# A change to a kernel

A Trainium2 kernel in raw Bass. Each change is traced through the code before it is run; then its result is given, and at the end why.

## The inputs

From the reference program:

~~~python
D_MODEL = 2048
BATCH = 1
SEQ = 1024
DEPTH = 1
DEC_BATCH = 8
DEC_SEQ = 8
PAST_LEN = 1024
PAGE_SIZE = 128
HEAD_DIM = 128
DIL_PAIRS = ((128, 1), (512, 4), (2048, 16))
N_GROUPS_A = len(DIL_PAIRS)
HEADS_PER_GROUP_A = 4
N_QH_A = N_GROUPS_A * HEADS_PER_GROUP_A
N_KVH_A = HEADS_PER_GROUP_A
WIDTH_A = HEADS_PER_GROUP_A * HEAD_DIM
WINDOW_MAX = 2048
N_QH_B = 8
N_KVH_B = 2
WIDTH_B = N_QH_B * HEAD_DIM
N_IDX_HEADS = 4
IDX_DIM = 64
TOPK_MAX = 256
BLOCK = 128
ROPE_THETA = 10000.0
EPS = 1e-6
SPLIT_SIZES = (N_QH_A * HEAD_DIM, N_KVH_A * HEAD_DIM, N_KVH_A * HEAD_DIM, WIDTH_A,
               N_QH_B * HEAD_DIM, N_KVH_B * HEAD_DIM, N_KVH_B * HEAD_DIM, WIDTH_B,
               N_IDX_HEADS * IDX_DIM, IDX_DIM, N_IDX_HEADS, D_MODEL, D_MODEL)
D_IN = sum(SPLIT_SIZES)
kernel_name = 'hybrid_dilated_dsa_gated_decode_step'
_drawn_inputs = setup_inputs
def setup_inputs(seed: int = 0) -> dict:
    key = jax.random.key(seed)
    ks = jax.random.split(key, 20)
    n_pages = PAST_LEN // PAGE_SIZE
    n_pool = (5 * DEC_BATCH * n_pages + 3) // 4
    win_buf = min(WINDOW_MAX, PAST_LEN)
    def nrm(k, shape, s=1.0):
        return s * jax.random.normal(k, shape, jnp.float32)
    page_table = jax.random.permutation(ks[7], n_pool)[: DEC_BATCH * n_pages].reshape(DEC_BATCH, n_pages).astype(jnp.int32)
    return {
        'x_prompt': nrm(ks[0], (BATCH, SEQ, D_MODEL)),
        'x_sample': nrm(ks[1], (DEC_BATCH, DEC_SEQ, D_MODEL)),
        'cache_win_k': nrm(ks[2], (DEPTH, DEC_BATCH, win_buf, N_KVH_A, HEAD_DIM)),
        'cache_win_v': nrm(ks[3], (DEPTH, DEC_BATCH, win_buf, N_KVH_A, HEAD_DIM)),
        'cache_k': nrm(ks[4], (DEPTH, n_pool, PAGE_SIZE, N_KVH_B, HEAD_DIM)),
        'cache_v': nrm(ks[5], (DEPTH, n_pool, PAGE_SIZE, N_KVH_B, HEAD_DIM)),
        'cache_idx_k': nrm(ks[6], (DEPTH, n_pool, PAGE_SIZE, IDX_DIM)),
        'page_table': page_table,
        'c_prompt': nrm(ks[8], (BATCH, D_MODEL)),
        'c_sample': nrm(ks[9], (DEC_BATCH, D_MODEL)),
        'g_norm': 1.0 + nrm(ks[10], (DEPTH, D_MODEL), 0.02),
        'w_ada': nrm(ks[11], (DEPTH, D_MODEL, 3 * D_MODEL), D_MODEL ** -0.5),
        'b_ada': nrm(ks[12], (DEPTH, 3 * D_MODEL), 0.02),
        'w_in': nrm(ks[13], (DEPTH, D_MODEL, D_IN), D_MODEL ** -0.5),
        'w_pa': nrm(ks[14], (DEPTH, WIDTH_A, D_MODEL), WIDTH_A ** -0.5),
        'w_pb': nrm(ks[15], (DEPTH, WIDTH_B, D_MODEL), WIDTH_B ** -0.5),
        'w_out': nrm(ks[16], (DEPTH, D_MODEL, D_MODEL), D_MODEL ** -0.5),
        'g_final': 1.0 + nrm(ks[17], (D_MODEL,), 0.02),
    }
def setup_inputs(seed=0):
    import zlib
    import numpy as np
    out = dict(_drawn_inputs(seed))
    spreads = {}
    factors = {'g_norm': 3.166, 'g_final': 2.826}
    for name, (base, spread) in spreads.items():
        noise = np.random.default_rng([zlib.crc32(name.encode()), seed]).standard_normal(out[name].shape)
        drawn = base * np.exp(spread * noise) if base else spread * noise
        out[name] = __import__('jax').numpy.asarray(drawn.astype(out[name].dtype))
    for name, factor in factors.items():
        out[name] = (out[name] * factor).astype(out[name].dtype)
    return out
~~~

## The kernel

This version passes the check below. Parts that the changes do not touch are left out, as marked.

~~~python
from contextlib import ExitStack
import numpy as np
import concourse.bass as bass
from concourse import mybir
F32 = mybir.dt.float32
F32R = mybir.dt.float32r
BF16 = mybir.dt.bfloat16
I32 = mybir.dt.int32
ALU = mybir.AluOpType
ACT = mybir.ActivationFunctionType
AX = mybir.AxisListType.X
P = 128
D = 2048
KT = D // P
SEQ = 1024
NB, NT = 8, 8
SMP = NB * NT
TOK = SEQ + SMP
QT = SEQ // P
TT = QT + 1
PAST = 1024
PAGES = PAST // P
POOL_PAGES = 80
HD = 128
HA, HB, KVB, GRP = 4, 8, 2, 3
IH, ID = 4, 64
# ... lines 27 to 31 left out
CHUNKS = ((0, 384), (384, 736), (736, 1088))
# ... lines 33 to 35 left out
N_IDX = 3
N_MAIN = 44
N_GATE = 32
COL_QI, COL_KI, COL_G = 5632, 5888, 5956
T_QA, T_KA, T_VA, T_ZA = N_IDX, N_IDX + 12, N_IDX + 16, N_IDX + 20
T_QB, T_KB, T_VB, T_ZB = N_IDX + 24, N_IDX + 32, N_IDX + 34, N_IDX + 36
T_G = N_IDX + N_MAIN
N_PROJ = T_G + N_GATE
ADA_C = 256
# ... lines 45 to 47 left out
def shape_tables():
    pos = np.concatenate([np.arange(SEQ), np.tile(PAST + np.arange(NT), NB)]).astype(np.float32)
    def rot(dim):
        half = dim // 2
# ... lines 52 to 66 left out
    rows = np.arange(P)
# ... lines 68 to 97 left out
def need(eng, sem, value):
    if not (isinstance(value, int) and value <= 0):
        eng.wait_ge(sem, value)
def decode_step(nc, ins, outs, scr):
    ctx = ExitStack()
    with ctx:
        base = (nc.sbuf_base + 63) // 64 * 64
        def at(name, shape, dt, off):
            return nc.alloc_sbuf_tensor_at(name, shape, dt, offset=base + off)
        def sem(name):
            return ctx.enter_context(nc.semaphore(name))
        banks = ctx.enter_context(nc.psum_tensor("banks", [P, 8, 512], F32))
# ... lines 110 to 119 left out
        H_HI, H_LO = 4352, 4352 + KT * TOK * 4
        h_hi = at("h_hi", [P, KT, TOK], F32R, H_HI)
        h_lo = at("h_lo", [P, KT, TOK], F32R, H_LO)
        xn_t = at("xn_t", [P, KT, TOK], F32, H_LO)
        W0 = H_LO + KT * TOK * 4
        w_hi = at("w_hi", [P, 2, KT, P], F32R, W0)
        w_lo = at("w_lo", [P, 2, KT, P], F32R, W0 + 16384)
        w_raw = at("w_raw", [P, KT, P], F32, W0 + 32768)
        rot_cos = at("rot_cos", [P, TOK], F32, W0 + 40960)
        rot_sin = at("rot_sin", [P, TOK], F32, W0 + 45312)
        col = at("col", [P, 2, TOK], F32, W0 + 49664)
        rot_a = at("rot_a", [P, 2, 384], F32, W0 + 58368)
        rot_b = at("rot_b", [P, 2, 384], F32, W0 + 61440)
        gate_w = at("gate_w", [P, KT, P], F32, W0 + 40960)
        c_late = at("c_late", [P, KT, 32], F32, W0 + 58368)
        gate_r = at("gate_r", [P, P], F32, W0 + 60416)
        fold_late = at("fold_late", [P, 9], F32, W0 + 60928)
        work = at("work", [P, TOK], F32, W0 + 64512)
        best8 = at("best8", [P, 8], F32, W0 + 68864)
# ... lines 139 to 144 stand in the diff
        diag = at("diag", [P, P], F32, W0 + 37280)
        mask_i = at("mask_i", [P, SMP], F32, W0 + 37792)
        qi_own = at("qi_own", [P, IH, NB // 2, 32], F32, W0 + 38400)
        relu_s = at("relu_s", [P, 2, TOK], F32, W0 + 40960)
        qi_t = at("qi_t", [P, 2, TOK], F32, W0 + 49664)
        ki_two = at("ki_two", [P, TOK], F32, W0 + 64512)
        pages_n = at("pages_n", [1, NB * PAGES], I32, 4064)
        x_in = at("x_in", [P, 2, D], F32, W0)
        x_sq = at("x_sq", [P, D], F32, W0 + 16384)
        c_rows = at("c_rows", [9, D], F32, W0 + 24576)
        c_silu = at("c_silu", [9, D], F32, W0 + 32768)
        bada_r = at("bada_r", [48, P], F32, W0 + 40960)
        gn_r = at("gn_r", [KT, P], F32, W0 + 41472)
        c_pad = at("c_pad", [P, KT, 32], F32, W0 + 67136)
# ... lines 159 to 185 left out
        w_landed = sem("w_landed")
        w_hi_set = sem("w_hi_set")
        w_lo_set = sem("w_lo_set")
        chunk_done = sem("chunk_done")
        chunk_free = sem("chunk_free")
# ... lines 191 to 201 left out
        score_done = sem("score_done")
        relu_set = sem("relu_set")
        acc_step = sem("acc_step")
        acc_set = sem("acc_set")
        acc_stored = [sem(f"acc_stored{i}") for i in range(2)]
# ... lines 207 to 210 left out
        x_tiles = [(ins["x_prompt"][0, t * P:(t + 1) * P, :], P) for t in range(QT)]
        x_tiles.append((ins["x_sample"].rearrange("b t d -> (b t) d"), SMP))
        w_in = ins["w_in"][0]
        w_ada = ins["w_ada"][0]
        def load_tile(sp, t, src, width=P):
# ... lines 216 to 234 stand in the diff
                    nc.tensor.matmul(dst, w_hi[:, par, k, 0:width], h_lo[:, k, a:b], start=False, stop=False)
# ... lines 236 to 241 stand in the diff
            for k in part:
                pe.wait_ge(lo_set, k + 1)
                for c, (a, b) in enumerate(CHUNKS):
                    dst = banks[:, IDX_BANKS[t][c], 0:b - a]
                    nc.tensor.matmul(dst, w_hi[:, t, k, :], h_hi[:, k, a:b], start=(k == 0), stop=False)
                    nc.tensor.matmul(dst, w_hi[:, t, k, :], h_lo[:, k, a:b], start=False, stop=False)
                    mm = nc.tensor.matmul(dst, w_lo[:, t, k, :], h_hi[:, k, a:b], start=False, stop=(k == KT - 1))
                    if k == KT - 1:
                        mm.then_inc(chunk_done, 1)
        def third_products(pe):
            t, width = 2, ID + IH
            pe.wait_ge(w_lo_set, t + 1)
            for c, (a, b) in enumerate(CHUNKS):
                need(pe, chunk_free, c)
                for k in range(KT):
# ... lines 257 to 259 left out
                    mm = nc.tensor.matmul(dst, w_lo[:, 0, k, 0:width], h_hi[:, k, a:b], start=False,
                                          stop=(k == KT - 1))
                mm.then_inc(chunk_done, 1)
        def leave_index(dve, t):
            rows, half = min(IDX_SRC[t][1], P) // ID * ID, ID // 2
            for c, (a, b) in enumerate(CHUNKS):
                n, s, bank = b - a, (t + c) % 2, IDX_BANKS[t][c]
                need(dve, rot_set, 3 * t + c - 1)
                dve.wait_ge(chunk_done, 3 * t + c + 1)
# ... lines 269 to 274 left out
                nc.vector.tensor_tensor(rot_a[0:rows, s, 0:n], banks[0:rows, bank, 0:n], rot_cos[0:rows, a:b],
                                        ALU.mult).then_inc(chunk_free, 1)
                dve.wait_ge(chunk_free, 3 * t + c + 1)
# ... lines 278 to 282 left out
        def last_products(pe, t, par, b0, part):
            for x in part:
                k = LAST_ORDER[x]
                for c, (a, b) in enumerate(CHUNKS):
                    if x == 0 and b0 == 0:
                        pe.wait_ge(chunk_free, 3 * t + c - 2)
                    dst = banks[:, b0 + c, 0:b - a]
                    nc.tensor.matmul(dst, w_hi[:, par, k, :], h_hi[:, k, a:b], start=(x == 0), stop=False)
                    nc.tensor.matmul(dst, w_hi[:, par, k, :], h_lo[:, k, a:b], start=False, stop=False)
                    mm = nc.tensor.matmul(dst, w_lo[:, par, k, :], h_hi[:, k, a:b], start=False, stop=(x == KT - 1))
                    if x == KT - 1:
                        mm.then_inc(chunk_done, 1)
            return mm
        def leave_act(act, t, par, earlier, func, b0=0):
            need(act, col_stored[par], 16 * earlier)
            for c, (a, b) in enumerate(CHUNKS):
# ... lines 299 to 305 stand in the diff
                need(dve, rot_set, rotated + c - 1)
# ... lines 307 to 318 stand in the diff
                                        ALU.add).then_inc(rot_set, 1)
                if between:
                    between(dve)
        def conditioned(dst, c, w, n):
            for m in range(KT // 4):
                for j in range(4):
                    mm = nc.tensor.matmul(dst[32 * j:32 * j + 32, 0:n], c[:, 4 * m + j, :], w[:, 4 * m + j, :],
                                          start=(m == 0), stop=(m == KT // 4 - 1), skip_group_check=True)
            return mm
        def folded(dst, rows, pick, n):
            for m in range(n // P):
                mm = nc.tensor.matmul(dst[:, m * 9:m * 9 + 9], rows[:, m * P:(m + 1) * P], pick[:], start=True, stop=True)
            return mm
        IDX_SRC = [(w_in[:, COL_QI:COL_QI + P], P), (w_in[:, COL_QI + P:COL_QI + 2 * P], P),
                   (w_in[:, COL_KI:COL_KI + ID + IH], ID + IH)]
        RUNS = [(T_QA, 4, "rot", True), (T_QA + 8, 4, "rot", True), (T_VA, 2, ACT.Copy, False),
                (T_ZA, 2, ACT.Silu, False), (T_QB, 5, "rot", False), (T_VB, 1, ACT.Copy, False),
                (T_ZB, 4, ACT.Silu, True), *[(T_G + 8 * n, 4, ACT.Sigmoid, True) for n in range(4)]]
# ... lines 337 to 346 stand in the diff
        HIDDEN = 4 * TT
        A0 = H_HI
        k_t = at("k_t", [P, HA + KVB, TOK], F32, A0)
        VW = (HA + KVB) * HD
        v_tok = at("v_tok", [P, TT, VW], F32, A0 + 26112)
        q_tile = [at(f"q_tile{i}", [P, GRP * HA + HB, P], F32, A0 + off) for i, off in enumerate((53760, 76288))]
        o_tok = [at(f"o_tok{i}", [P, (HA + HB) * HD], F32, A0 + off) for i, off in enumerate((64000, 86528))]
        o_t = [at(f"o_t{i}", [P, HA + HB, P], F32, A0 + off) for i, off in enumerate((70144, 120320))]
        keep_f = at("keep_f", [P, SEQ], F32, A0 + 92672)
        p_buf = [at(f"p_buf{i}", [P, 15 * P], F32, A0 + off) for i, off in enumerate((96768, 104448, 196992))]
        p_t = at("p_t", [P, 2, SEQ], F32, A0 + 112128)
        mask_b = at("mask_b", [P, 15 * P], BF16, A0 + 126464)
        keep_b = at("keep_b", [P, 2, SEQ], BF16, A0 + 130304)
# ... lines 360 to 405 left out
        T_BANK, O_BANK = 6, 7
# ... lines 407 to 424 left out
        def columns_stored(eng):
            eng.wait_ge(col_stored[0], 16 * ((N_PROJ - N_IDX) // 2))
            eng.wait_ge(col_stored[1], 16 * ((N_PROJ - N_IDX) // 2))
        def store_keys_values(sp):
            sp.wait_ge(kv_act, 2 * TT)
            sp.wait_ge(kv_dve, 3 * TT)
            for src, cols, big, small in ((k_tok, (0, 512), "win_k_prompt", "win_k_sample"),
# ... lines 432 to 438 left out
                sp.dma_start(flat_rows(outs[small]), src[0:SMP, QT, a:b]).then_inc(kv_stored, 16)
        def sp_attention(sp):
# ... lines 441 to 454 left out
            for x, (a, b) in enumerate(KV_PARTS):
                sp.dma_start(kiT[:, a:b], proj[2, 0:ID, a:b]).then_inc(kv_landed[x], 16)
            load_queries(0)
            columns_stored(sp)
            sp.wait_ge(mask_stored, 16 * len(PICKS))
# ... lines 460 to 465 left out
            for i in range(QT):
# ... lines 467 to 471 left out
                if i >= 2:
                    need(sp, keep_cast, i - 2)
                    sp.dma_start(keep_f[:, 0:(i + 1) * P], scr["keep"][i - 2][:, 0:(i + 1) * P]).then_inc(keep_landed, 16)
# ... lines 475 to 483 left out
            sp.wait_ge(s_done, PER * (QT - 1))
            sp.wait_ge(att_stored[0], 16 * QT // 2)
# ... lines 486 to 488 left out
        def act_attention(act):
            nc.scalar.activation(ssum[:, 15:16], epst[:], ACT.Exp)
            for t in range(TT):
                rows = ROWS_OF(t)
                act.wait_ge(kv_turned, t + 1)
                b0 = 4 * (t % 2)
                nc.scalar.copy(k_tok[0:rows, t, 0:HA * HD], banks[0:rows, b0, :]).then_inc(kv_act, 1)
                nc.scalar.copy(v_tok[0:rows, t, 0:HA * HD], banks[0:rows, b0 + 1, :]).then_inc(kv_act, 1)
# ... lines 497 to 541 left out
        def dve_attention(dve):
            for t in range(TT):
                rows = ROWS_OF(t)
                dve.wait_ge(kv_turned, t + 1)
                b0 = 4 * (t % 2) + 2
                nc.vector.tensor_copy(k_tok[0:rows, t, 512:768], banks[0:rows, b0, 0:256]).then_inc(kv_dve, 1)
                nc.vector.tensor_copy(v_tok[0:rows, t, 512:768], banks[0:rows, b0, 256:512]).then_inc(kv_dve, 1)
                nc.vector.tensor_copy(ki_tok[0:rows, t, :], banks[0:rows, b0 + 1, 0:ID]).then_inc(kv_dve, 1)
            dve.wait_ge(mask_cast, 1)
            for n in range(last_step):
# ... lines 552 to 585 left out
                if 0 <= m < NJ:
# ... lines 587 to 593 left out
                    c0 = (h if kind == "A" else HA + h) * HD
# ... lines 595 to 597 left out
        def pe_attention(pe):
            pe.wait_ge(chunk_free, 3 * (N_PROJ - 1))
            for t in range(TT):
                rows = ROWS_OF(t)
                if t == 1:
                    pe.wait_ge(chunk_free, 3 * N_PROJ)
# ... lines 604 to 607 left out
                b0 = 4 * (t % 2)
# ... lines 609 to 613 left out
                if t == 0:
                    pe.wait_ge(chunk_free, 3 * (N_PROJ - 1) + 1)
# ... lines 616 to 620 left out
            def pieces(start, width):
# ... lines 622 to 626 left out
            def scores(n):
# ... lines 628 to 638 left out
                for lhs, kh, key0, width, mask in strips:
                    for a, b in pieces(at_col, width):
                        dst = banks[:, s_bank(n) + a // 512, a % 512:a % 512 + b - a]
                        mm = nc.tensor.matmul(dst, lhs, k_t[:, kh, key0 + a - at_col:key0 + b - at_col], start=True,
# ... lines 643 to 645 left out
                        if mask is not None:
                            mm = nc.tensor.matmul(dst, identb[:], mask[:, a - at_col:b - at_col], start=False, stop=True)
                        else:
                            mm = nc.tensor.matmul(dst[:, width - P:width], identb[:], mask_b[:, 14 * P:15 * P],
                                                  start=False, stop=True)
                    at_col += width
                mm.then_inc(s_done, 1)
# ... lines 653 to 664 left out
            def values(n):
# ... lines 666 to 669 left out
                c0 = h * HD if kind == "A" else (HA + h // (HB // KVB)) * HD
                for b in range(blocks_of(n)):
                    mm = nc.tensor.matmul(banks[:, O_BANK, 0:HD], p_t[:, n % 2, b * P:(b + 1) * P],
                                          v_tok[:, b, c0:c0 + HD], start=(b == 0), stop=(b == blocks_of(n) - 1))
                mm.then_inc(pv_done, 1)
# ... lines 675 to 697 left out
        TA = NKA // P
# ... lines 699 to 813 left out
        def sp_sample(sp):
# ... lines 815 to 818 left out
            sp.wait_ge(att_stored[0], 16 * QT // 2)
            sp.wait_ge(att_stored[1], 16 * QT // 2)
# ... lines 821 to 828 left out
        def pool_sample(pool):
            pool.wait_ge(pv_done, NJ)
            nc.gpsimd.memset(qa_own[:], 0.0).then_inc(smp_cast, 1)
            nc.gpsimd.tensor_copy(k_s[:], k_t[:, :, SEQ:TOK]).then_inc(smp_cast, 1)
# ... lines 833 to 945 left out
        def pe_sample(pe):
# ... lines 947 to 974 left out
            def body(b, par, half, last):
# ... lines 976 to 987 left out
                for a, z, bank in ((0, 512, 0), (512, NKA, 1), (NKA, NKA + SMP, 1)):
                    c0 = a - 512 * bank
                    mask = mask_sb[:, a:z] if a < NKA else maskn[:, par, :]
                    mm = nc.tensor.matmul(banks[:, bank, c0:c0 + z - a], identb[:], mask, start=False, stop=True,
                                          skip_group_check=True)
                mm.then_inc(sa_done, 1)
# ... lines 994 to 996 left out
                if not last:
                    pe.wait_ge(k_landed[1 - par], (half + (1 + par)) * RAW)
# ... lines 999 to 1008 left out
                for a, z, bank in strips():
                    mm = nc.tensor.matmul(banks[0:SMP, 3 + bank, 0:z - a], rep_own[:, par, :], keep_sb[:, a:z],
                                          start=False, stop=True, skip_group_check=True)
                mm.then_inc(sb_done, 1)
# ... lines 1013 to 1035 left out
                else:
                    pe.wait_ge(v_next_landed[par], half * RAW)
# ... lines 1038 to 1040 left out
                for c in range(TA + 1):
                    for h in range(HA):
                        v = win_v[par][:, c, h * HD:(h + 1) * HD] if c < TA else v_tok[0:SMP, QT, h * HD:(h + 1) * HD]
                        mm = nc.tensor.matmul(banks[32 * h:32 * h + 32, 1, 0:HD], pa_t[0:P if c < TA else SMP, c, :],
                                              v, start=(c == 0), stop=(c == TA), skip_group_check=True)
                mm.then_inc(pva_done, 1)
                pe.wait_ge(pb_out, b + 1)
                for c in range(PAGES + 1):
                    for kv in range(KVB):
                        c0 = (HA + kv) * HD
                        v = pool_v[par][:, c, kv * HD:(kv + 1) * HD] if c < PAGES else v_tok[0:SMP, QT, c0:c0 + HD]
                        w = pb_t[0:P if c < PAGES else SMP, c, kv * 32:(kv + 1) * 32]
                        mm = nc.tensor.matmul(banks[32 * kv:32 * kv + 32, 3, 0:HD], w, v, start=(c == 0),
                                              stop=(c == PAGES), skip_group_check=True)
                mm.then_inc(so_done, 1)
# ... lines 1056 to 1140 left out
        def sp_merge(sp):
            sp.wait_ge(so_done, NB - 1)
            sp.wait_ge(prep_set, 6 * NB)
            for ch, (a, b) in enumerate(COLS):
# ... lines 1145 to 1170 left out
                if whole < 3:
                    sp.dma_start(y_row[0:SMP, 2, :], x_tiles[QT][0]).then_inc(x_row_landed, 16)
# ... lines 1173 to 1197 left out
        def act_merge(act):
# ... lines 1199 to 1207 left out
            def squares(ch, c):
# ... lines 1209 to 1212 left out
                for j, t in enumerate(TILES[ch]):
                    rows = ROWS_OF(t)
                    last = nc.scalar.activation(sq_out[0:rows, j, :], y_row[0:rows, j, bass.ds(c * P, P)], ACT.Square,
                                                accum_out=sq_sum[0:rows, bass.ds(c, 1), j])
                last.then_inc(r_squared, 1)
# ... lines 1218 to 1244 left out
        def dve_merge(dve):
# ... lines 1246 to 1274 left out
            def add_rows(ch, c, par):
# ... lines 1276 to 1280 left out
                last = nc.vector.tensor_tensor(dst, banks[:, 6 + par, 0:whole * P].rearrange("p (t n) -> p t n", n=P),
                                               dst, ALU.add)
                if whole < 3:
                    dst = y_row[0:SMP, 2, bass.ds(c * P, P)]
                    last = nc.vector.tensor_tensor(dst, banks[0:SMP, 6 + par, 2 * P:3 * P], dst, ALU.add)
                last.then_inc(r_added, 1)
# ... lines 1287 to 1295 left out
            def normal(ch, j):
                t = TILES[ch][j]
                rows = ROWS_OF(t)
                for i in range(2):
                    part = y_row[0:rows, j, i * (D // 2):(i + 1) * (D // 2)]
                    last = nc.vector.scalar_tensor_tensor(out=part, in0=part, scalar=rstd[0:rows, t:t + 1],
                                                          in1=g_row[i][0:rows, :], op0=ALU.mult, op1=ALU.mult)
                last.then_inc(y_norm, 1)
# ... lines 1304 to 1351 left out
        def pe_merge(pe, turn_outputs):
            def three_passes(dst, par, ks, n, hi, lo, before=None):
                for k in ks:
# ... lines 1355 to 1358 left out
                    mm = nc.tensor.matmul(dst, u_lo[par][:, k, :], hi[:, k, 0:n], start=False, stop=(k == ks[-1]))
# ... lines 1360 to 1400 left out
        def pick_round(dve):
            nc.vector.max(best8[:], work[:])
            dve.drain()
            nc.vector.match_replace(work[:], best8[:], work[:], TAKEN)
            dve.drain()
# ... lines 1406 to 1409 left out
        def own_queries(dve):
            nc.vector.memset(qi_own[:], 0.0).then_inc(idx_zeroed, 1)
            dve.wait_ge(idx_zeroed, 1)
            dve.wait_ge(rot_set, 6)
            for h in range(IH):
                src = qi_t[ID * (h % 2):ID * (h % 2) + ID, h // 2, SEQ:TOK].rearrange(
                    "p (j b t) -> p j b t", b=2, t=NT)
                for b in range(2):
                    last = nc.vector.tensor_copy(qi_own[ID * b:ID * b + ID, h, :, b * NT:(b + 1) * NT], src[:, :, b, :])
            last.then_inc(idx_pair_set, 1)
        def index_scores(dve):
            dve.wait_ge(wi_turned, 1)
            nc.vector.tensor_copy(wi_tok[:], banks[:, 5, 0:TT * IH].rearrange("p (t h) -> p t h", h=IH))\
                .then_inc(idx_pair_set, 1)
            dve.wait_ge(idx_landed, 2 * 16)
            dve.wait_ge(idx_pair_set, 2)
            n = 0
# ... lines 1427 to 1434 stand in the diff
                for h in range(IH):
                    dve.wait_ge(relu_set, n + 1)
                    need(dve, acc_step, n)
                    if h == 0:
                        nc.vector.tensor_scalar(out, relu_s[:, n % 2, 0:width], wi_tok[:, t, h:h + 1], None,
                                                ALU.mult).then_inc(acc_step, 1)
                    else:
                        nc.vector.scalar_tensor_tensor(out=out, in0=relu_s[:, n % 2, 0:width],
# ... lines 1443 to 1448 stand in the diff
                nc.vector.tensor_tensor(tail, tail, own[:], ALU.add).then_inc(acc_set, 1)
        @block.sync
        def _(sp):
            sp.dma_start(c_rows[0:8, :], ins["c_sample"]).then_inc(small_in, 16)
            sp.dma_start(c_rows[8:9, :], ins["c_prompt"]).then_inc(small_in, 16)
# ... lines 1454 to 1456 left out
            sp.dma_start(x_in[0:SMP, 0, :], x_tiles[QT][0]).then_inc(x_landed[0], 16)
# ... lines 1458 to 1460 left out
            def load_ada(n):
                need(sp, ada_used, n - 2)
                c0 = n % 2 * D + n // 2 * ADA_C
# ... lines 1464 to 1474 left out
            for n in range(5, ADA_N):
                load_ada(n)
                if n == 8:
                    load_tile(sp, 1, *IDX_SRC[1])
            sp.dma_start(rot_cos[:], ins["rot"][2]).then_inc(rot_ready, 16)
            sp.dma_start(rot_sin[:], ins["rot"][3]).then_inc(rot_ready, 16)
            load_tile(sp, 2, *IDX_SRC[2])
            sp.wait_ge(w_lo_set, N_IDX)
            sp.dma_start(diag[:], ins["mask_p"][:, 14 * P:15 * P]).then_inc(idx_landed, 16)
            sp.dma_start(mask_i[:], ins["mask_i"]).then_inc(idx_landed, 16)
            sp.wait_ge(chunk_done, 6)
            sp.wait_ge(idx_copies, 16 * NB * PAGES)
            for g in range(2):
                sp.dma_start(pages_g[g][:].rearrange("p c b d -> p (c b) d"),
                             scr["pages"][g * NB * PAGES // 2:(g + 1) * NB * PAGES // 2].rearrange("n p d -> p n d"))\
# ... lines 1490 to 1500 stand in the diff
            with sp.Fori(0, N_GATE // 2) as i:
                load_tile(sp, 2 * i + T_G, w_in[:, bass.ds(i * (2 * P) + COL_G, P)])
                sp.wait_ge(rot_set, ROT_ALL)
                sp.wait_ge(ada_used, i + ADA_N)
                sp.dma_start(gate_w[:], w_ada[:, bass.ds(i * P + 2 * D, P)].rearrange("(k p) n -> p k n", p=P))\
                    .then_inc(gate_w_landed, 16)
                load_tile(sp, 2 * i + (T_G + 1), w_in[:, bass.ds(i * (2 * P) + (COL_G + P), P)])
            sp_attention(sp)
        @block.gpsimd
        def _(pool):
# ... lines 1511 to 1518 left out
            for b in range(NB):
                with pool.Fori(0, PAGES) as j:
                    page = pool.value_load(pages_n[0:1, bass.ds(j + b * PAGES, 1)], min_val=0,
                                           max_val=POOL_PAGES - 1)
                    pool.dma_start(scr["pages"][bass.ds(j * NB + b, 1)][0],
                                   ins["cache_idx_k"][0, bass.ds(page, 1)][0]).then_inc(idx_copies, 16)
            pool.wait_ge(rot_set, 3 * N_IDX)
# ... lines 1526 to 1532 stand in the diff
            for first, pairs, how, pick in RUNS:
                if pick:
                    if picks:
                        pool.wait_ge(mask_picked, 2 * picks)
                        pool.dma_start(scr["keep"][picks - 1], work[:]).then_inc(mask_stored, 16)
                        pool.wait_ge(mask_stored, 16 * picks)
                    else:
                        pool.wait_ge(acc_stored[0], 16 * 4)
                        pool.wait_ge(acc_stored[1], 16 * 3)
                    pool.dma_start(work[:], scr["score"][picks]).then_inc(work_landed, 16)
                    picks += 1
                with pool.Fori(0, pairs) as i:
                    for u in range(2):
                        par = (first + u) % 2
                        if how == "rot":
                            pool.wait_ge(rot_set, 6 * i + (rotated + 3 * (u + 1)))
                        else:
                            pool.wait_ge(chunk_free, 6 * i + 3 * (first + u + 1))
# ... lines 1551 to 1555 left out
            pool.dma_start(scr["keep"][picks - 1], work[:]).then_inc(mask_stored, 16)
            pool_attention(pool)
        @block.scalar
        def _(act):
# ... lines 1560 to 1578 left out
            def high_rows(ks):
                for k in ks:
                    act.wait_ge(h_set, k + 1)
                    nc.scalar.copy(h_hi[:, k, :], xn_t[:, k, :]).then_inc(hi_set, 1)
# ... lines 1583 to 1593 left out
            for n in range(4, ADA_N):
                if n == 9:
                    split_hi(act, 1, 1)
# ... lines 1597 to 1603 left out
            split_hi(act, 2, 0, IDX_SRC[2][1])
            for n in range(NB // 2 * PAGES // 4):
                act.wait_ge(idx_turned, n + 1)
                nc.scalar.copy(past_t[n // 4][:, n // 2 % 2, n % 2 * 512:(n % 2 + 1) * 512], banks[:, 6 + n % 2, :])\
                    .then_inc(idx_copied, 1)
# ... lines 1609 to 1629 stand in the diff
                        if how == ACT.Sigmoid and u == 1:
                            gate_rows(i + (first - T_G) // 2)
                        if how != "rot":
                            leave_act(act, t, par, i + (first + u - N_IDX) // 2, how)
            split_hi(act, N_PROJ - 1, (N_PROJ - 1) % 2)
            gate_rows(ADA_G - 1)
            leave_act(act, N_PROJ - 2, N_PROJ % 2, (N_PROJ - N_IDX) // 2 - 1, ACT.Sigmoid)
            leave_act(act, N_PROJ - 1, (N_PROJ - 1) % 2, (N_PROJ - N_IDX) // 2 - 1, ACT.Sigmoid, 3)
            act_attention(act)
        @block.vector
        def _(dve):
# ... lines 1641 to 1724 left out
            dve.wait_ge(acc_stored[0], 16 * 4)
            rotated = 3 * N_IDX
            picks = 0
            for first, pairs, how, pick in RUNS:
                last = first + 2 * pairs == N_PROJ
                if first == T_G:
                    nc.vector.memset(c_late[:], 0.0).then_inc(c_copied, 1)
                    nc.vector.tensor_reduce(fold_late[:], ident[:].rearrange("p (j i) -> p i j", j=4)[:, 0:9, :], AX,
                                            ALU.add).then_inc(c_copied, 1)
                    dve.wait_ge(c_copied, 5)
                    nc.vector.tensor_copy(c_late[:, :, 0:9], c_keep[:]).then_inc(c_copied, 1)
# ... lines 1736 to 1742 stand in the diff
                        if how == "rot":
                            leave_rotated(dve, t, par, i + (first + u - N_IDX) // 2, 6 * i + (rotated + 3 * u), HD // 2,
                                          between=pick_round if pick else None)
                        elif pick:
                            for c in range(3):
                                pick_round(dve)
                        if pick:
                            for c in range(ROUNDS - 3):
                                pick_round(dve)
                if how == "rot":
                    rotated += 6 * pairs
                if last:
                    split_lo(dve, N_PROJ - 1, (N_PROJ - 1) % 2)
# ... lines 1756 to 1764 left out
        def _(pe):
# ... lines 1766 to 1816 left out
            pe.wait_ge(chunk_free, 6)
# ... lines 1818 to 1824 left out
            pe.wait_ge(rot_set, 3 * N_IDX)
            four = slice(ID, ID + IH)
            for t in range(QT):
                nc.tensor.transpose(banks[:, 5, t * IH:(t + 1) * IH], wi_r[four, t * P:(t + 1) * P], ident[four, four])
            for j in range(NB // 2):
                tr = nc.tensor.matmul(banks[32 * j:32 * j + 16, 5, QT * IH:TT * IH],
                                      wi_r[four, SEQ + 16 * j:SEQ + 16 * j + 16], ident[four, four],
                                      start=True, stop=True)
# ... lines 1833 to 1843 stand in the diff
                            half = slice(ID * (h % 2), ID * (h % 2) + ID)
                            mm = nc.tensor.matmul(banks[:, pick_bank(n + h % 2) + a // 512, 0:b - a],
                                                  qi_t[half, h // 2, t * P:(t + 1) * P], ki_two[half, a:b],
                                                  start=True, stop=True)
# ... lines 1848 to 1868 stand in the diff
            with pe.Fori(0, N_GATE // 2 - 1) as i:
                products(pe, 2 * i + T_G, T_G % 2)
                pe.wait_ge(gate_w_landed, i * 16 + 16)
                pe.wait_ge(mod_r_set, i + ADA_N)
                conditioned(banks[:, 6], c_late, gate_w, P).then_inc(ada_used, 1)
                products(pe, 2 * i + (T_G + 1), (T_G + 1) % 2)
# ... lines 1875 to 1877 left out
            pe.wait_ge(w_lo_set, t0 + 1)
# ... lines 1879 to 1882 left out
            pe.wait_ge(w_lo_set, t1 + 1)
# ... lines 1884 to 1904 left out
def kernel(**inputs):
# ... lines 1906 to 1913 left out
    for name, a in given.items():
        arrays[f"in_{name}"] = a
        ins[name] = nc.dram_tensor(f"in_{name}", a.shape, _mybir.dt.from_np(a.dtype), kind="ExternalInput").ap()
    for name, shape in _OUTS:
        outs[name] = nc.dram_tensor(f"out_{name}", shape, _mybir.dt.float32, kind="ExternalOutput").ap()
    scr = {name: nc.dram_tensor(f"scratch_{name}", shape, _mybir.dt.float32, kind="Internal").ap()
# ... lines 1920 to 1923 left out
~~~

## The check

Each version is built for the chip and then run in the instruction-level simulator with its race detector on. The run must end, and the outputs must be finite and agree with the reference within bounds. A version can fail by a data race, a semaphore race, a deadlock, NaN or inf, wrong values, a read of memory that it has not written, or a refusal by the build. The simulator fills memory that was never written with NaN and refuses most reads of bytes that still belong to an earlier tile.

## Change 1, to the kernel above

~~~diff
--- before.py
+++ after.py
@@ -139,6 +139,7 @@
         pages_g = [at(f"pages_g{g}", [P, PAGES // 2, NB, ID], F32, W0 + 8192 + 16384 * g) for g in range(2)]
         past_t = [at(f"past_t{g}", [P, NB // 4, PAST], F32, W0 + 16384 * g) for g in range(2)]
         w_first = at("w_first", [P, KT, P], F32, W0 + 24576)
+        w_second = at("w_second", [P, KT, P], F32, W0 + 16384)
         wi_r = at("wi_r", [P, TOK], F32, W0 + 32768)
         acc = [at(f"acc{i}", [P, TOK], F32, off) for i, off in enumerate((W0 + 58368, W0 + 32768))]
         wi_tok = at("wi_tok", [P, TT, IH], F32, W0 + 37120)
@@ -216,19 +217,22 @@
             need(sp, w_lo_set, t)
             sp.dma_start(w_raw[:, :, 0:width], src.rearrange("(k p) n -> p k n", p=P)).then_inc(w_landed, 16)
         def split_hi(act, t, par, width=P):
-            raw = w_first if isinstance(t, int) and t == N_IDX else w_raw
+            raw = {N_IDX: w_first, N_IDX + 1: w_second}.get(t, w_raw) if isinstance(t, int) else w_raw
             act.wait_ge(w_landed, 16 * (t + 1))
             need(act, chunk_done, 3 * (t - 1))
             nc.scalar.copy(w_hi[:, par, :, 0:width], raw[:, :, 0:width]).then_inc(w_hi_set, 1)
         def split_lo(dve, t, par, width=P):
-            raw = w_first if isinstance(t, int) and t == N_IDX else w_raw
+            raw = {N_IDX: w_first, N_IDX + 1: w_second}.get(t, w_raw) if isinstance(t, int) else w_raw
             dve.wait_ge(w_hi_set, t + 1)
             nc.vector.tensor_tensor(w_lo[:, par, :, 0:width], raw[:, :, 0:width], w_hi[:, par, :, 0:width],
                                     ALU.subtract).then_inc(w_lo_set, 1)
         def products(pe, t, par, width=P):
             pe.wait_ge(w_lo_set, t + 1)
             for c, (a, b) in enumerate(CHUNKS):
-                need(pe, chunk_free, 3 * t + c - 2)
+                if isinstance(t, int) and t == N_IDX + 1:
+                    pe.wait_ge(relu_set, IH * len(PICKS))
+                else:
+                    need(pe, chunk_free, 3 * t + c - 2)
                 for k in range(KT):
                     dst = banks[0:width, c, 0:b - a]
                     nc.tensor.matmul(dst, w_hi[:, par, k, 0:width], h_hi[:, k, a:b], start=(k == 0), stop=False)
@@ -236,6 +240,16 @@
                     mm = nc.tensor.matmul(dst, w_lo[:, par, k, 0:width], h_hi[:, k, a:b], start=False,
                                           stop=(k == KT - 1))
                 mm.then_inc(chunk_done, 1)
+        def main_pieces(pe, pieces):
+            for x in pieces:
+                k, c = x // 3, x % 3
+                a, b = CHUNKS[c]
+                dst = banks[:, MAIN_BANK + c, 0:b - a]
+                nc.tensor.matmul(dst, w_hi[:, 1, k, :], h_hi[:, k, a:b], start=(k == 0), stop=False)
+                nc.tensor.matmul(dst, w_hi[:, 1, k, :], h_lo[:, k, a:b], start=False, stop=False)
+                mm = nc.tensor.matmul(dst, w_lo[:, 1, k, :], h_hi[:, k, a:b], start=False, stop=(k == KT - 1))
+                if k == KT - 1:
+                    mm.then_inc(chunk_done, 1)
         IDX_BANKS = ((0, 1, 2), (4, 5, 6), (3, 0, 1))
         def first_products(pe, t, part):
             pe.wait_ge(w_lo_set, t + 1)
@@ -299,7 +313,7 @@
                 act.wait_ge(chunk_done, 3 * t + c + 1)
                 act.wait_ge(chunk_free, 3 * t + c)
                 nc.scalar.activation(col[:, par, a:b], banks[:, b0 + c, 0:b - a], func).then_inc(chunk_free, 1)
-        def leave_rotated(dve, t, par, earlier, rotated, half, rows=P, plain=0, between=None):
+        def leave_rotated(dve, t, par, earlier, rotated, half, rows=P, plain=0, between=None, b0=0):
             need(dve, col_stored[par], 16 * earlier)
             for c, (a, b) in enumerate(CHUNKS):
                 n, s = b - a, (par + c) % 2
@@ -307,12 +321,12 @@
                 dve.wait_ge(chunk_done, 3 * t + c + 1)
                 need(dve, chunk_free, 3 * t + c)
                 if plain:
-                    nc.vector.tensor_copy(col[rows:rows + plain, par, a:b], banks[rows:rows + plain, c, 0:n])
+                    nc.vector.tensor_copy(col[rows:rows + plain, par, a:b], banks[rows:rows + plain, b0 + c, 0:n])
                 for q in range(0, rows, half):
                     o = q + half if q // half % 2 == 0 else q - half
-                    nc.vector.tensor_tensor(rot_b[o:o + half, s, 0:n], banks[q:q + half, c, 0:n],
+                    nc.vector.tensor_tensor(rot_b[o:o + half, s, 0:n], banks[q:q + half, b0 + c, 0:n],
                                             rot_sin[q:q + half, a:b], ALU.mult)
-                nc.vector.tensor_tensor(rot_a[0:rows, s, 0:n], banks[0:rows, c, 0:n], rot_cos[0:rows, a:b],
+                nc.vector.tensor_tensor(rot_a[0:rows, s, 0:n], banks[0:rows, b0 + c, 0:n], rot_cos[0:rows, a:b],
                                         ALU.mult).then_inc(chunk_free, 1)
                 dve.wait_ge(chunk_free, 3 * t + c + 1)
                 nc.vector.tensor_tensor(col[0:rows, par, a:b], rot_a[0:rows, s, 0:n], rot_b[0:rows, s, 0:n],
@@ -337,10 +351,16 @@
         ROT_ALL = 3 * N_IDX + sum(6 * run[1] for run in RUNS if run[2] == "rot")
         ROUNDS = TOPK // 8 // 8
         LAST_ORDER = (*range(0, 6), *range(12, 15), *range(6, 12), 15)
-        PICKS = [*range(2, QT), QT]
+        PICKS = [QT, *range(2, QT)]
+        SLOT = lambda t: t - 2
         ROWS_OF = lambda t: SMP if t == QT else P
         WIDTH_OF = lambda t: TOK if t == QT else (t + 1) * P
-        pick_bank = lambda n: 3 * (n % 2) if PICKS[n // IH] == QT else 2 * (n % 4)
+        def pick_bank(n):
+            t = PICKS[n // IH]
+            return 3 * (n % 2) if t == QT else n % 4 if WIDTH_OF(t) <= 512 else 2 * (n % 2)
+        MAIN_BANK = 5
+        MAIN_PIECES = {(2, 2): 2, (3, 0): 3, (3, 2): 3, (4, 0): 3, (4, 2): 3, (5, 0): 4, (5, 2): 4, (6, 0): 4, (6, 2): 5,
+                       (7, 0): 5, (7, 2): 12}
         X_ROWS = lambda s: SMP if s == 0 else P
         X_COLS = lambda s: slice(SEQ, TOK) if s == 0 else slice((s - 1) * P, s * P)
         X_BANK = (4, 5, 6, 2)
@@ -1427,8 +1447,8 @@
             for j, t in enumerate(PICKS):
                 width = WIDTH_OF(t)
                 need(dve, acc_stored[j % 2], 16 * (j // 2))
-                if t == QT:
-                    split_lo(dve, N_IDX, N_IDX % 2)
+                if t == QT - 1:
+                    split_lo(dve, N_IDX + 1, 0)
                 if width < TOK:
                     nc.vector.memset(acc[j % 2][:, width:TOK], -BIG)
                 out = acc[j % 2][:, 0:width]
@@ -1443,6 +1463,8 @@
                                                        scalar=wi_tok[:, t, h:h + 1], in1=out, op0=ALU.mult,
                                                        op1=ALU.add).then_inc(acc_step, 1)
                     n += 1
+                    if n == 2:
+                        split_lo(dve, N_IDX, 1)
                 own = mask_i if t == QT else diag
                 tail = acc[j % 2][:, width - ROWS_OF(t):width]
                 dve.wait_ge(acc_step, n)
@@ -1490,11 +1512,13 @@
                     .then_inc(idx_pages, 16)
             sp.wait_ge(idx_turned, 8)
             sp.dma_start(w_first[:], w_in[:, 0:P].rearrange("(k p) n -> p k n", p=P)).then_inc(w_landed, 16)
+            sp.wait_ge(score_done, IH)
+            sp.wait_ge(w_hi_set, N_IDX + 1)
+            sp.dma_start(w_second[:], w_in[:, P:2 * P].rearrange("(k p) n -> p k n", p=P)).then_inc(w_landed, 16)
             sp.wait_ge(acc_set, len(PICKS))
             sp.dma_start(rot_cos[:], ins["rot"][0]).then_inc(rot_ready, 16)
             sp.dma_start(rot_sin[:], ins["rot"][1]).then_inc(rot_ready, 16)
             sp.wait_ge(acc_stored[1], 16 * 3)
-            load_tile(sp, N_IDX + 1, w_in[:, P:2 * P])
             with sp.Fori(1, N_MAIN // 2) as i:
                 for u in range(2):
                     load_tile(sp, 2 * i + (N_IDX + u), w_in[:, bass.ds(i * (2 * P) + u * P, P)])
@@ -1526,7 +1550,7 @@
             pool.dma_start(scr["proj"][2, 0:ID, :], ki_two[0:ID, :]).then_inc(ki_stored, 16)
             for j, t in enumerate(PICKS):
                 pool.wait_ge(acc_set, j + 1)
-                pool.dma_start(scr["score"][j], acc[j % 2][:]).then_inc(acc_stored[j % 2], 16)
+                pool.dma_start(scr["score"][SLOT(t)], acc[j % 2][:]).then_inc(acc_stored[j % 2], 16)
             pool.wait_ge(ki_stored, 16)
             rotated = 3 * N_IDX
             picks = 0
@@ -1609,21 +1633,26 @@
             n = 0
             for t in PICKS:
                 width = WIDTH_OF(t)
-                if t == QT:
-                    split_hi(act, N_IDX, N_IDX % 2)
+                if t == QT - 2:
+                    act.wait_ge(score_done, IH)
+                    split_hi(act, N_IDX + 1, 0)
                 for h in range(IH):
                     act.wait_ge(score_done, n + 1)
                     need(act, acc_step, n - 1)
                     nc.scalar.activation(relu_s[:, n % 2, 0:width], flat(pick_bank(n), P, width),
                                          ACT.Relu, scale=IH ** -0.5 * ID ** -0.5).then_inc(relu_set, 1)
                     n += 1
+                    if n == 2:
+                        split_hi(act, N_IDX, 1)
             def gate_rows(g):
                 act.wait_ge(ada_used, g + (ADA_N + 1))
                 act.wait_ge(ada_folded, g + ADA_N)
                 nc.scalar.copy(gate_r[:], banks[:, 6, 0:P]).then_inc(mod_r_set, 1)
             for first, pairs, how, pick in RUNS:
                 last = first + 2 * pairs == N_PROJ
-                with act.Fori(0, pairs - last) as i:
+                if first == T_QA:
+                    split_hi(act, first + 2, first % 2)
+                with act.Fori(int(first == T_QA), pairs - last) as i:
                     for u in range(2):
                         t, par = 2 * i + (first + u), (first + u) % 2
                         split_hi(act, t + 1, 1 - par)
@@ -1736,7 +1765,16 @@
                 if pick:
                     picks += 1
                     dve.wait_ge(work_landed, 16 * picks)
-                with dve.Fori(0, pairs - last) as i:
+                if first == T_QA:
+                    for u in range(2):
+                        t, par = first + u, (first + u) % 2
+                        if u:
+                            split_lo(dve, t + 1, 1 - par)
+                        leave_rotated(dve, t, par, 0, rotated + 3 * u, HD // 2, between=pick_round,
+                                      b0=0 if u else MAIN_BANK)
+                        for c in range(ROUNDS - 3):
+                            pick_round(dve)
+                with dve.Fori(int(first == T_QA), pairs - last) as i:
                     for u in range(2):
                         t, par = 2 * i + (first + u), (first + u) % 2
                         split_lo(dve, t + 1, 1 - par)
@@ -1833,11 +1871,23 @@
             tr.then_inc(wi_turned, 1)
             pe.wait_ge(idx_pair_set, 2)
             pe.wait_ge(idx_copied, 8)
-            n = 0
-            for t in PICKS[:-1]:
+            for h in range(IH):
+                need(pe, relu_set, h - 1)
+                half = slice(ID * (h % 2), ID * (h % 2) + ID)
+                for a in range(0, PAST, 512):
+                    for j in range(NB // 2):
+                        nc.tensor.matmul(banks[32 * j:32 * j + 32, pick_bank(h) + a // 512, :], qi_own[:, h, j, :],
+                                         past_t[j // 2][:, j % 2, a:a + 512], start=True, stop=True)
+                for j in range(NB // 2):
+                    c0 = SEQ + 16 * j
+                    mm = nc.tensor.matmul(banks[32 * j:32 * j + 16, pick_bank(h) + 2, 0:SMP], qi_t[half, h // 2, c0:c0 + 16],
+                                          ki_two[half, SEQ:TOK], start=True, stop=True)
+                mm.then_inc(score_done, 1)
+            n, piece = IH, 0
+            for t in PICKS[1:]:
                 width = WIDTH_OF(t)
                 for h0 in range(0, IH, 2):
-                    need(pe, relu_set, n - 2)
+                    pe.wait_ge(relu_set, n - 1 if n == IH else n - 2 if width <= 512 else n)
                     for a in range(0, width, 512):
                         b = min(a + 512, width)
                         for h in (h0, h0 + 1):
@@ -1848,21 +1898,14 @@
                             if b == width:
                                 mm.then_inc(score_done, 1)
                     n += 2
-            for h in range(IH):
-                need(pe, relu_set, n - (h > 0))
-                half = slice(ID * (h % 2), ID * (h % 2) + ID)
-                for a in range(0, PAST, 512):
-                    for j in range(NB // 2):
-                        nc.tensor.matmul(banks[32 * j:32 * j + 32, pick_bank(n) + a // 512, :], qi_own[:, h, j, :],
-                                         past_t[j // 2][:, j % 2, a:a + 512], start=True, stop=True)
-                for j in range(NB // 2):
-                    c0 = SEQ + 16 * j
-                    mm = nc.tensor.matmul(banks[32 * j:32 * j + 16, pick_bank(n) + 2, 0:SMP], qi_t[half, h // 2, c0:c0 + 16],
-                                          ki_two[half, SEQ:TOK], start=True, stop=True)
-                mm.then_inc(score_done, 1)
-                n += 1
-            pe.wait_ge(relu_set, n - 1)
-            with pe.Fori(0, N_MAIN // 2) as i:
+                    more = MAIN_PIECES.get((t, h0), 0)
+                    if more and not piece:
+                        pe.wait_ge(relu_set, IH)
+                        pe.wait_ge(w_lo_set, N_IDX + 1)
+                    main_pieces(pe, range(piece, piece + more))
+                    piece += more
+            products(pe, N_IDX + 1, 0)
+            with pe.Fori(1, N_MAIN // 2) as i:
                 for u in range(2):
                     products(pe, 2 * i + (N_IDX + u), (N_IDX + u) % 2)
             pe.wait_ge(c_copied, 6)
~~~

### Trace

1. The diff, hunk by hunk.
 - `w_second` is a new name at W0+16384, 8192 bytes.
 - `split_hi` and `split_lo` choose `w_second` for integer t=4. `products` at t=4 waits `relu_set` 28 instead of `chunk_free`.
 - `main_pieces` computes tile 3 in banks 5 to 7.
 - `leave_rotated` gains `b0`.
 - `PICKS` puts QT first; `SLOT`, `pick_bank`, `MAIN_BANK` and `MAIN_PIECES` are set.
 - The vector score loop moves the splits of tiles 3 and 4.
 - Sync loads `w_second` early and drops `load_tile` of tile 4. Pool stores through `SLOT`.
 - The scalar loop moves its splits, peels tile 5's and starts its Fori at 1. The vector engine peels tiles 3 and 4.
 - The PE does the sample scores first, then the others with pieces between, then `products(4)`, then Fori from 1.

2. Bytes under `w_second`. `w_lo` starts at W0+16384 with 16·128·4 = 8192 bytes per parity, so `w_second` is exactly `w_lo[:,0]`, and also `past_t[1]`. `w_first` is `w_lo[:,1]` and `pages_g[1]`. `w_hi[:,0]` is `past_t[0]`, and `w_hi[:,1]` is `pages_g[0]`. Can the new DMA land on `past_t[1]` while it is read? Sync waits `score_done` 4. All reads of `past_t` are in the four sample heads, and each increments on its last matmul; the Trainium skill's TensorE page says matmuls complete in program order. The DMA is ordered after them.

3. Tile 3's split now runs at n==2. Scalar waits `w_landed` 64 and `chunk_done` 6. The `w_first` load waits only `idx_turned` 8, so no score is needed for it. Scalar itself has passed `idx_turned` 8, hence the reads of `pages_g[0]` under `w_hi[:,1]` are over. Vector's `split_lo` waits `w_hi_set` 4 and subtracts in place, with the same addresses for input and output. Both engines have handled two heads by then, so neither split needs a later relu. No cycle.

4. Tile 4's split. Scalar at t=6 waits `score_done` 4, `w_landed` 80 and `chunk_done` 9; writing `w_hi[:,0]` over `past_t[0]` is safe. Can 80 be met by mixed increments? Sync waits `w_hi_set` 4 before issuing `w_second`, and that follows `w_landed` 64, so only one load is in flight. Vector at t=7 waits `w_hi_set` 5. Main pieces read only parity 1, so neither write touches them.

5. Sample scores first: banks 0-2 at h=0 and 3-5 at h=1. Is bank 5 still holding weights being copied to `wi_tok`? The PE waits `idx_pair_set` 2, whose second increment is that copy. Banks 3, 0 and 1 of index tile 2 have left by `rot_set` 9. `idx_copied` 8 covers `past_t`, and `qi_own` is the other pair increment. h=2 waits `relu_set` 1, h=3 waits 2: each earlier user of the banks has been read.

6. Scalar reads 128 rows of bank+2, while `banks[32 * j:32 * j + 16, pick_bank(h) + 2, 0:SMP]` writes 16 of each 32. Is the other half NaN now that no ordinary score precedes it? Bank 2 had index tile 0's chunk 2 (352 columns, all 128 rows), and bank 5 had tile 1's chunk 1 (352 columns). Stale but finite; a start flag clears bits, not data, by the skill's PSUM page. Those rows carry no sample token.

7. Later score banks. n=4 uses banks 0,1 and waits relu 3, which is the read of h=2. n=6 uses 2,3 and waits 4, so h=3 is read. n=8 uses 0,1, waits 6, so n=4,5 are read. n=10 waits 8. At t=4 the width is 640: n=12 takes 0-1, n=13 takes 2-3, and the wait is 12. The last trip, n=26, waits 26. ACT needs `score_done` n+1, already issued for every relu asked for. No deadlock and no shared bank.

8. `main_pieces`: the counts sum 2+3+3+3+3+4+4+4+5+5+12 = 48 = 16·3. x=0..2 start the three banks at k=0; x=45..47 carry stop and take `chunk_done` from 9 to 12. The first piece waits relu 4, so bank 5 has been read by sample h=3, and `w_lo_set` 4. Scores stay in banks 0-3, so no start flag clears the open sums.

9. `products(4)` writes banks 0-2 after relu 28 and `w_lo_set` 5; this replaces the removed `pe.wait_ge(relu_set, n - 1)`. `chunk_done` reaches 15. Then t=5, c=0 waits `chunk_free` 13, which is tile 4's chunk 0 leaving bank 0. The symbolic t takes the `else` branch.

10. The peeled scalar and vector work. Scalar: `split_hi(5, 1)` waits `w_landed` 96 and `chunk_done` 12, so tile 3 no longer reads `w_hi[:,1]`; Fori i=1 then splits 6 and 7. Vector: tile 3 leaves with b0=5, `chunk_done` 10..12 and `chunk_free` 9..11; at u=1 `split_lo(5, 1)` waits `w_hi_set` 6, then tile 4 leaves with b0=0 and `rotated` 12. Scratch slots run 1,0,1 then 0,1,0; tile 4 chunk 0 waits `rot_set` 11, the last reader of slot 0. Round counts per tile stay 3 + (ROUNDS-3). The table wait does not stand inside the old loop either; it must lie in left-out lines before it, which this change does not alter.

11. Sync without `load_tile(4)`: the loop's first load is tile 5, with `need(sp, w_lo_set, 5)`, met at vector's t=7. `w_raw` covers `acc[1]`, `wi_tok`, `diag`, `mask_i` and `qi_own`; sync has waited `acc_set` 7 and `acc_stored[1]` 48. Seven picks still give four stores on sem 0 and three on sem 1.

12. Slots: t=2..7 go to 0..5 and QT to 6, which matches `scr["score"][picks]` and `keep[i - 2]`. `acc[1]` lies on `wi_r`, first written at j=1 after `wi_turned`. `relu_s` at full width from n=0 lies over the index rotation tables, whose readers ended at `rot_set` 9, which the PE waits for before any score. Left-out users of `PICKS` cannot be checked; nothing printed uses its order otherwise.

13. Weighing: no access was found unordered, and every count meets its wait. The riskiest new access is the `w_second` load over `past_t[1]`, closed by `sp.wait_ge(score_done, IH)`; next is bank 5 in the first piece, closed by `pe.wait_ge(relu_set, IH)`. The forecast is a pass.

Verdict before the run: it passes the check (chance of passing: 86 in 100).

### Result

The version passed the check. It also gave the right result on a Trainium2 chip.

## Why change 1 passed

A near version failed with a semaphore race:

~~~text
SemaphoreRace: SP (I-254) increments semaphore 126:w_landed from 64 to 80 and is not ordered after Activation (I-4108)'s wait for it >= 64, which can be met by SP (I-252) (incremented it to 64) and also by this update: on hardware the wait may pass after either.
~~~

From that version to this one:

~~~diff
--- before.py
+++ after.py
@@ -1514,4 +1514,5 @@
             sp.dma_start(w_first[:], w_in[:, 0:P].rearrange("(k p) n -> p k n", p=P)).then_inc(w_landed, 16)
             sp.wait_ge(score_done, IH)
+            sp.wait_ge(w_hi_set, N_IDX + 1)
             sp.dma_start(w_second[:], w_in[:, P:2 * P].rearrange("(k p) n -> p k n", p=P)).then_inc(w_landed, 16)
             sp.wait_ge(acc_set, len(PICKS))
~~~

The change issues two weight loads, `w_first` and `w_second`, on one counter, `w_landed`, and `split_hi` for tile 3 waits for it to reach 64. The easiest place to break was the spacing of those loads. With only `sp.wait_ge(score_done, IH)` between them, the second load depends on the PE's sample scores. Those scores need relus 1 and 2 from the scalar engine, but the scalar engine does its tile 3 wait after relu 2, so nothing orders that wait before the second load.

The near version's message shows this: SP's increment from 64 to 80 "is not ordered after Activation (I-4108)'s wait for it >= 64". The wait is likely tile 3's `act.wait_ge(w_landed, 16 * (t + 1))`, since 16·4 = 64.

The added `sp.wait_ge(w_hi_set, N_IDX + 1)` asks for 4. Tile 3's copy brings `w_hi_set` to 4 and comes after that wait, so the 64-to-80 load is issued only once the wait has passed. The rule comes from the message: an update that could also meet a wait must be ordered after it, or after the increments that the wait counted. The DMA page gives the chip-side reason: two DMAs in flight on one semaphore can fill each other's count.

In the kernel before the change, `load_tile(sp, N_IDX + 1, ...)` stood behind `acc_set` 7, and the QT pick's relus, which that count needs, came after tile 3's split on the scalar engine.

The trace in hindsight. Step 4 decided it: it asked whether mixed increments could meet a count and named `w_hi_set` 4 as the line that leaves one load in flight. It put the question at 80 (tile 4's wait), whereas the near version's message concerns the wait for 64, which the same line closes.

Step 11 is true in "`w_raw` covers `acc[1]`, `wi_tok`, `diag`, `mask_i` and `qi_own`": `w_raw` spans W0+32768 to W0+40960, while `qi_own` starts at W0+38400 and takes 4·4·32·4 = 2048 bytes, so it ends at W0+40448. That still lies inside, so the words hold.



Step 10's rotation-table wait and step 12's other users of `PICKS` rested on left-out lines; the pass settles both for the simulator, and the chip run also gave right values.

To carry over. When a change moves a load earlier and it shares a semaphore with a preceding load, check that its issue is ordered after the wait for the preceding count, by a signal that the waiting engine gives after that wait, or after the increments that this wait counts.
